# A change to a kernel

A Trainium2 kernel in raw Bass. Each change is traced through the code before it is run; then its result is given, and at the end why.

## The inputs

From the reference program:

~~~python
D_MODEL = 1024
BATCH = 1
SEQ = 1024
DEPTH = 1
SSM_GROUP = 16
SSM_GROUPS = 32
SSM_WIDTH = SSM_GROUP * SSM_GROUPS
SSM_STATE = 64
HEAD_DIM = 64
HEADS_PER_GROUP = 8
ATTN_PATTERNS = ((128, 1), (512, 4), (2048, 16))
N_ATTN_GROUPS = 3
ATTN_WIDTH = HEADS_PER_GROUP * HEAD_DIM
QKV_WIDTH = N_ATTN_GROUPS * ATTN_WIDTH
QBLK = 128
IN_WIDTH = SSM_WIDTH + 3 * QKV_WIDTH + 2 * D_MODEL
SPLIT_POINTS = (SSM_WIDTH, SSM_WIDTH + QKV_WIDTH, SSM_WIDTH + 2 * QKV_WIDTH,
                SSM_WIDTH + 3 * QKV_WIDTH, SSM_WIDTH + 3 * QKV_WIDTH + D_MODEL)
N_EXPERTS = 64
TOP_K = 8
N_EXPERT_GROUPS = 8
TOPK_GROUPS = 4
EXPERT_HIDDEN = 256
SHARED_HIDDEN = 256
ROUTED_SCALE = 2.5
DISPATCH_BLK = 128
LN_EPS = 1e-5
DEEPNORM_ALPHA = (2 * DEPTH) ** 0.25
DEEPNORM_BETA = (8 * DEPTH) ** -0.25
kernel_name = "s5_dilated_attn_gated_moe_deepnorm"
~~~

The reference program's inputs, by name, type and shape:

~~~text
x: float32 [1, 1024, 1024]
w_in: float32 [1, 1024, 7168]
b_in: float32 [1, 7168]
ssm_lam_re: float32 [1, 32, 64]
ssm_lam_im: float32 [1, 32, 64]
ssm_log_dt: float32 [1, 32]
ssm_b_re: float32 [1, 32, 64, 16]
ssm_b_im: float32 [1, 32, 64, 16]
ssm_c_re: float32 [1, 32, 16, 64]
ssm_c_im: float32 [1, 32, 16, 64]
ssm_d: float32 [1, 32, 16]
w_glu: float32 [1, 512, 512]
w_br_ssm: float32 [1, 512, 1024]
w_br_attn: float32 [1, 512, 1024]
w_out: float32 [1, 1024, 1024]
ln1_g: float32 [1, 1024]
ln1_b: float32 [1, 1024]
router_w: float32 [1, 1024, 64]
router_bias: float32 [1, 64]
exp_w_gate: float32 [1, 64, 1024, 256]
exp_w_up: float32 [1, 64, 1024, 256]
exp_w_down: float32 [1, 64, 256, 1024]
sh_w_gate: float32 [1, 1024, 256]
sh_w_up: float32 [1, 1024, 256]
sh_w_down: float32 [1, 256, 1024]
ln2_g: float32 [1, 1024]
ln2_b: float32 [1, 1024]
~~~

## The kernel

This version passes the check below. Parts that the changes do not touch are left out, as marked.

~~~python
from contextlib import ExitStack
import numpy as np
import concourse.bass as bass
from concourse import mybir
F32 = mybir.dt.float32
F32R = mybir.dt.float32r
BF16 = mybir.dt.bfloat16
FP16 = mybir.dt.float16
I32 = mybir.dt.int32
ALU = mybir.AluOpType
ACT = mybir.ActivationFunctionType
AX = mybir.AxisListType
P = 128
D = 1024
L = 1024
KD = D // P
NT = L // P
SSM_W, SSM_C, SSM_G, SSM_N = 512, 16, 32, 64
PAIRS = SSM_G // 2
T = 8
NCH = L // T
KP0 = (T - 1) * SSM_C
NG, NH, DH = 3, 8, 64
HP = NH // 2
# ... lines 25 to 27 left out
NB_COL = IN_W // P
ROW = DH + 2
NE, EH = 64, 256
TOPK = 8
CAP = 160
# ... lines 33 to 40 left out
        self.eng, self.sem, self.base, self.n = eng, sem, 0, 0
# ... lines 42 to 50 left out
        self.before, self.n, self.per_turn = self.base + self.n, 0, per_turn
# ... lines 52 to 55 left out
def mm3(eng, out, lh, ll, rh, rl, first, last):
    eng.matmul(out, lh, rh, start=first, stop=False, skip_group_check=True)
    eng.matmul(out, lh, rl, start=False, stop=False, skip_group_check=True)
    return eng.matmul(out, ll, rh, start=False, stop=last, skip_group_check=True)
# ... lines 60 to 67 left out
    def sb(self, name, shape, dt=F32):
        return self.stack.enter_context(self.nc.sbuf_tensor(name, shape, dt))
    def ps(self, name, shape, dt=F32):
        return self.stack.enter_context(self.nc.psum_tensor(name, shape, dt))
    def sem(self, name):
        self.sems.append(self.nc.alloc_semaphore(name))
        return self.sems[-1]
def constants(nc, m):
    c = {}
    c["ident"] = m.sb("ident", [P, P])
# ... lines 78 to 84 left out
        ident, band, pair = (c[n][:, :] for n in ("ident", "mask_band", "mask_pair"))
# ... lines 86 to 141 left out
    for part in (6.28125, 1.9350051879882812e-3, 3.0199159819e-7):
# ... lines 143 to 189 left out
class FirstWeights:
    RAW, WR, TURNS = 3, 2, NG * HP
    def __init__(self, m, io):
        self.raw = m.sb("w_raw_first", [P, 2048])
        self.hi, self.lo = m.sb("w_hi_first", [P, 1024], F32R), m.sb("w_lo_first", [P, 1024], F32R)
        self.v_raw = m.sb("v_w_raw", [P, self.RAW, 512])
        by_k = lambda t: t.rearrange("p (k n) -> p k n", k=KD)
        self.qk_raw, self.both = by_k(self.raw[:, 0:1024]), self.raw[:, 1024:2048].rearrange("p (a b) -> p a b", a=4)
# ... lines 198 to 201 left out
        self.hi_made, self.lo_made = m.sem("qkw_hi_made"), m.sem("qkw_lo_made")
        self.k_pad_stored = m.sem("k_pad_stored")
        self.w_d = io["w_in"][0].rearrange("(q k) n -> q k n", k=KD)
# ... lines 205 to 207 left out
    def load(self, sp):
        sp.dma_start(self.qk_raw, self.columns(0)).then_inc(self.ld_qk, 16)
        sp.dma_start(self.k_first, self.columns(1)).then_inc(self.ld_k0, 16)
        for n in range(self.RAW):
            sp.dma_start(self.v_raw[:, n, :], self.w_d[:, n, C_V:C_V + 512]).then_inc(self.ld_v[n], 16)
    def split_hi(self, act):
        act.wait_ge(self.ld_qk, 16)
        act.activation(self.q_hi, self.qk_raw, ACT.Copy, scale=-LO).then_inc(self.hi_made, 1)
    def split_lo(self, dve):
        dve.wait_ge(self.hi_made, 1)
        dve.scalar_tensor_tensor(out=self.q_lo, in0=self.qk_raw, scalar=-LO, in1=self.q_hi.bitcast(F32),
                                 op0=ALU.mult, op1=ALU.subtract).then_inc(self.lo_made, 1)
def mixer_input(nc, m, cst, io, xT_hi, xT_lo, keep, scr, first):
    with ExitStack() as stack:
        a = Memory(nc, stack)
        x_tok = keep["x_tok"]
        RAW, WR = 4, 2
# ... lines 225 to 233 left out
        b_raw = a.sb("b_raw", [P, 2, PAIRS, SSM_C])
# ... lines 235 to 237 left out
        c_pow = a.sb("c_pow", [P, 2, PAIRS, T + 1, SSM_C])
# ... lines 239 to 247 left out
        w_stage = a.sb("w_stage", [P, 2, 2, P])
        w_prod = a.sb("w_prod", [P, 4, 2, P])
# ... lines 250 to 256 stand in the diff
        ld_x = [a.sem(f"ld_x{j}") for j in range(NT)]
        ld_dt, dt_ready, ld_lam, lam_copied = (a.sem(n) for n in ("ld_dt", "dt_ready", "ld_lam", "lam_copied"))
# ... lines 259 to 266 left out
        cpow_ready, zero_ready = a.sem("cpow_ready"), a.sem("zero_ready")
        staged, turned, copied_u, copied_w = a.sem("s5_staged"), a.sem("s5_turned"), a.sem("s5_ut"), a.sem("s5_wt")
        k_done, k_copied, v_done, v_copied = a.sem("s5_k"), a.sem("s5_kc"), a.sem("s5_v"), a.sem("s5_vc")
        ut_kept, stored, kd_ready = a.sem("s5_ut_kept"), a.sem("mi_stored"), a.sem("kd_ready")
        ident = cst["ident"]
        x_d = io["x"][0].rearrange("(p s) d -> p s d", s=NT)
        w_d = io["w_in"][0].rearrange("(q k) n -> q k n", k=KD)
        b_row = io["b_in"]
        TURNS = SSM_G // 4
# ... lines 276 to 281 left out
        def split_hi(act, n):
            act.wait_ge(ld_w[n % RAW], 16 * (n // RAW + 1))
            half, k = divmod(n - WR, KD)
            if k == KD - 1 and half >= 0:
                act.wait_ge(u_done, 4 * (half + 1))
            elif half >= 0:
                act.wait_ge(w_used, (KD - 1) * half + k + 1)
            act.activation(w_hi[:, n % WR, :], w_raw[:, n % RAW, :], ACT.Copy).then_inc(w_hi_made, 1)
# ... lines 290 to 314 left out
        with nc.Block() as block:
            @block.sync
            def _(sp):
# ... lines 318 to 334 left out
                sp.dma_start(d_row[:, :, :], io["ssm_d"].rearrange("o g c -> o (g c)").broadcast_to((SSM_C, SSM_G * SSM_C))
                             .rearrange("p (g c) -> p g c", c=SSM_C)).then_inc(ld_par, 16)
                sp.dma_start(bias_u[:, :], b_row[:, 0:SSM_W].broadcast_to((P, SSM_W))).then_inc(ld_bias, 16)
                for n in range(RAW, 2 * KD):
# ... lines 339 to 351 stand in the diff
                pool.memset(zeros[:, :], 0.0).then_inc(zero_ready, 1)
                pool.memset(b_pad[:, :, :, :], 0.0).then_inc(zero_ready, 1)
# ... lines 354 to 469 left out
            def _(dve):
                ch = Chain(dve, dve_ch)
                def split_lo(n):
                    dve.wait_ge(w_hi_made, n + 1)
                    dve.tensor_tensor(w_lo[:, n % WR, :], w_raw[:, n % RAW, :], w_hi[:, n % WR, :].bitcast(F32),
                                      ALU.subtract).then_inc(w_lo_made, 1)
# ... lines 476 to 532 left out
                    dve.tensor_copy(keep["states"][:, :, bass.ds(2 * it, 2), 1:NCH + 1],
                                    ps_v.rearrange("p a r k -> p r a k")).then_inc(v_copied, 1)
# ... lines 535 to 543 left out
                dve.wait_ge(k_copied, TURNS)
# ... lines 545 to 548 left out
class LateBuffers:
    def __init__(self, nc):
        with ExitStack() as stack:
# ... lines 552 to 575 stand in the diff
        with ExitStack() as stack:
            t = Memory(nc, stack)
            t.sb(name + "_below", [P, offset // 4])
            return t.sb(name, shape, dt)
def attention(nc, m, cst, io, xT_hi, xT_lo, keep, scr, first, late, merged):
    with ExitStack() as stack:
        a = Memory(nc, stack)
        RAW, WR = 3, 2
        NBLK, NU, TURNS = 8, 16, NG * HP
        GU = NU * HP
# ... lines 586 to 597 left out
        both = first.both
# ... lines 599 to 602 left out
        ps_all = a.ps("ps_mixer", [P, 8, 512])
        ps_st, ps_o, ps_p = ps_all[:, 0:4, :], ps_all[:, 4:6, :], ps_all[:, 6:8, :]
        ld_vw, ld_bv, v_done = first.ld_v, a.sem("ld_bv"), a.sem("v_done")
        ld_qk, ld_k0 = first.ld_qk, first.ld_k0
        vw_hi_made, vw_lo_made, vw_used, v_evac = a.sem("vw_hi_made"), a.sem("vw_lo_made"), a.sem("vw_used"), a.sem("v_evac")
        qk_hi_made, qk_lo_made = first.hi_made, first.lo_made
        bias_ready, pads_ready = a.sem("q_bias_ready"), a.sem("k_low_pads")
        proj_done, proj_hi, proj_lo, k_twice = a.sem("proj_done"), a.sem("proj_hi"), a.sem("proj_lo"), a.sem("k_twice")
        s_ready, m_ready, p_ready = a.sem("scores_ready"), a.sem("max_ready"), a.sem("probs_ready")
        t_ready = a.sem("turned_ready")
        tc_even, tc_odd = a.sem("probs_T_even"), a.sem("probs_T_odd")
        o_ready, o_evac = a.sem("o_ready"), a.sem("o_evac")
        stored = [a.sem("o_stored_0"), a.sem("o_stored_1")]
        scan_sem, scan_done = a.sem("scan_chain"), a.sem("scan_done")
# ... lines 617 to 626 stand in the diff
        rows_of = lambda h2: slice(64 * h2, 64 * h2 + 64)
# ... lines 628 to 639 left out
        def block_cols(g, blk, before=False):
# ... lines 641 to 711 left out
        def sp_load_qk(sp, n):
            sp.wait_ge(qk_lo_made, n if n > 2 else 1)
            sp.dma_start(qk_raw, first.columns(n)).then_inc(ld_qk, 16)
# ... lines 715 to 820 left out
        def pe_values(pe, w):
            h, blk, h2 = unit(w)
            g, hp = divmod(h, HP)
            pe.wait_ge((tc_even, tc_odd)[w % 2], w // 2 + 1)
            if w % GU == 0:
# ... lines 826 to 831 stand in the diff
                                v_cur[:, kb, P * hp + DH * h2:P * hp + DH * h2 + DH],
                                start=(j == 0), stop=(j == len(blocks) - 1))
            ins.then_inc(o_ready, 1)
# ... lines 835 to 838 left out
        def pe_units(pe, g):
            last = GU * (g + 1)
            for w in range(GU * g, last):
                h, u = divmod(w, NU)
                pe_score(pe, w)
# ... lines 844 to 851 stand in the diff
                    pe_values(pe, w - 2)
            more = g + 1 < NG
# ... lines 854 to 880 left out
        def dve_values(dve, w):
            h, blk, h2 = unit(w)
            dve.wait_ge(o_ready, w + 1)
            dve.tensor_copy(o_stage[:, blk, ROW * h2:ROW * h2 + DH], ps_o[:, w % 2, 0:DH]).then_inc(o_evac, 1)
        def dve_units(dve, g, chw):
            for w in range(GU * g, GU * (g + 1) + 2):
                h, u = divmod(w, NU)
                own = w < GU * (g + 1)
                if own:
                    dve_max(dve, w)
                if GU * g <= w - 1 < GU * (g + 1) and (w - 1) % 2:
# ... lines 892 to 897 stand in the diff
                if n >= 0 and at == 2 and n < HALVES - 1:
                    dve_weights(dve, chw, n)
                if own and h + 1 < TURNS:
                    if u in (2, 6, 10, 14):
                        dve_low(dve, h + 1, u // 8, u // 4 % 2)
                    if u == 1:
# ... lines 904 to 909 stand in the diff
            h, blk, h2 = unit(w)
            n, at = width(w), ROW * h2 + DH
            act.wait_ge(m_ready, w + 1)
            act.activation(probs[:, w % 2, 0:n], probs[:, w % 2, 0:n], ACT.Exp, scale=-1.0,
                           bias=o_stage[:, blk, at + 1:at + 2],
                           accum_out=o_stage[:, blk, at:at + 1]).then_inc(p_ready, 1)
        def act_turned(act, w):
            n = width(w)
            act.wait_ge(t_ready, w + 1)
            if w >= 2:
                act.wait_ge(o_ready, w - 1)
            act.activation(probs_T[:, 0, 0:n], ps_st[:, 2, 0:n], ACT.Copy).then_inc(tc_even, 1)
        def act_units(act, g):
            for w in range(GU * g, GU * (g + 1) + 1):
                h, u = divmod(w, NU)
# ... lines 925 to 932 stand in the diff
                if n >= 0 and at == 0 and n < HALVES - 1:
                    act_shift(act, n)
                if own and h + 1 < TURNS:
                    if u == 0:
                        act_split(act, 2 * h + 3)
                    if u in (1, 5, 9, 13):
# ... lines 939 to 944 stand in the diff
            hp, half = divmod(n, 2)
            return hp, half, NU * (2 * HP + hp) + 8 * (half + 1)
        def sp_load_prev(sp, n):
            hp, half, _ = half_of(n)
            if n == 0:
                sp.wait_ge(v_evac, NBLK * NG)
            if n >= 2:
                sp.wait_ge(y_stored[n % 2], 32 * (n // 2))
            for g in range(NG - 1):
                for j in range(2):
                    sp.wait_ge(stored[j], 16 * (HP * g + hp + 1))
                sp.dma_start(late.prev[:, n % 2, :, g, :],
                             scr["att"][g].rearrange("(p s) c -> p s c", s=NT)[:, 4 * half:4 * half + 4, 2 * ROW * hp:2 * ROW * hp + 2 * ROW]
                             ).then_inc(ld_prev[n % 2], 16)
        def sp_store_y(sp, n):
            hp, half, _ = half_of(n)
            sp.wait_ge(y_ready, n + 1)
            rows = scr["y"].rearrange("(p s) (h c) -> p s h c", s=NT, c=DH)
# ... lines 963 to 1001 stand in the diff
            w = late.wts[:, n % 2, :]
            three = lambda at: w[:, at:at + 24].rearrange("p (b g h) -> p b g h", b=4, g=3)
# ... lines 1004 to 1034 left out
        def pool_merge(pool, ch, n):
# ... lines 1036 to 1039 left out
            pool.wait_ge(o_evac, units)
            flat = prev.rearrange("p b g (h c) -> p b (g h) c", c=ROW)[:, :, :, 0:DH]
            ch.do(pool.tensor_tensor(own, own, wts[:, :, 2].unsqueeze(3).broadcast_to((P, 4, 2, DH)), ALU.mult))
            ch.do(pool.tensor_tensor(flat, flat, wts[:, :, 0:2].rearrange("p b g h -> p b (g h)").unsqueeze(3).broadcast_to((P, 4, 4, DH)), ALU.mult))
            ch.do(pool.tensor_tensor(flat[:, :, 0:2], flat[:, :, 0:2], own, ALU.add))
# ... lines 1045 to 1051 stand in the diff
        (y_hi, y_lo), (ya_hi, ya_lo) = late.y2, late.ya
        rhs = ((xT_hi, xT_lo), (xT_hi, xT_lo), late.y2, late.ya)
        ld_m, hi_made, lo_made, done = ([a.sem(f"m_{n}_{what}") for n in NAMES] for what in ("ld", "hi", "lo", "done"))
        gate_bias_ready, sig_made, prod_made, out_made, added = a.sem("m_gate_bias_ready"), [a.sem("m_sig0"), a.sem("m_sig1")], a.sem("m_prod_made"), a.sem("m_out"), a.sem("m_added")
        ld_glu, glu_hi_made, glu_lo_made = a.sem("ld_glu"), a.sem("glu_hi_made"), a.sem("glu_lo_made")
        gelu_made, y_turned, y_hi_made, y_lo_made = a.sem("gelu_made"), a.sem("y_turned"), a.sem("y_hi_made"), a.sem("y_lo_made")
# ... lines 1058 to 1103 stand in the diff
            hp = LAST_ORDER[i]
            for j in range(2):
                sp.wait_ge(y_stored[j], 32 * (hp + 1))
            if i >= 2:
# ... lines 1108 to 1114 stand in the diff
            for i in (2, 3):
                sp_load_y(sp, i)
            for w in (2, 3):
                sp.wait_ge(lo_made[w], 1)
# ... lines 1119 to 1127 left out
        def pe_product(pe, w, h):
            for k in range(KS[w]):
                ins = mm3(pe, bank(BANK[w] + h), hi[w][:, k, :], lo[w][:, k, :], rhs[w][0][:, k, half(h)], rhs[w][1][:, k, half(h)],
                          k == 0, k == KS[w] - 1)
            ins.then_inc(done[w], 1)
# ... lines 1133 to 1138 left out
        def pe_turn_heads(pe, i):
            pe.wait_ge(ld_y[i % 2], 16 * (i // 2 + 1))
            if i:
                pe.wait_ge(ya_lo_made, 2 * i)
            for f in range(2):
# ... lines 1144 to 1166 stand in the diff
                    pe.wait_ge(z_sig, n - 1)
                c, cols = n % 4, half(n // 4)
                for k in range(4):
# ... lines 1170 to 1185 stand in the diff
                pe_product(pe, 3, h)
            turns(pe, pe_turn)
        def split_hi(act, w, n):
            act.wait_ge(ld_m[w], 16 * n)
            act.activation(hi[w][:, :, :], raw[w], ACT.Copy).then_inc(hi_made[w], 1)
        def split_lo(dve, w, n):
            dve.wait_ge(hi_made[w], n)
            dve.tensor_tensor(lo[w][:, :, :], raw[w], hi[w][:, :, :].bitcast(F32), ALU.subtract).then_inc(lo_made[w], 1)
# ... lines 1194 to 1196 left out
        def act_turn(act, j, more):
            act.wait_ge(gate_bias_ready, j + 1)
            for w in range(4):
                if w < 2:
                    for h in range(2):
                        act.wait_ge(prod_made if w == 0 else added, 2 * j if w == 0 else j)
                        act_gate(act, w, j, h)
                if more:
                    act.wait_ge(done[w], 2 * j + 2)
                    split_hi(act, w, j + 2)
        def act_heads(act, i):
# ... lines 1208 to 1240 stand in the diff
                if n >= 4:
                    if n == 8:
                        act.wait_ge(z_done, 8)
                    act.wait_ge(y2_made, n - 3)
# ... lines 1245 to 1252 stand in the diff
                    act_gate(act, w, 0, h)
            for w in (1, 2, 3):
                act.wait_ge(done[w], 2)
                split_hi(act, w, 2)
            turns(act, act_turn)
        def dve_heads(dve, i):
# ... lines 1259 to 1278 stand in the diff
            if more:
                split_lo(dve, 3, j + 2)
        def dve_turn(dve, j, more):
            for w in range(2):
                if more:
# ... lines 1284 to 1307 stand in the diff
                    dve.wait_ge(y2_hi_made, n - 3)
# ... lines 1309 to 1316 stand in the diff
        with nc.Block() as block:
            @block.sync
            def _(sp):
                sp_load_bias(sp, 0)
                sp_load_qk(sp, 2)
                for g in range(NG):
# ... lines 1323 to 1329 left out
                            sp_load_v(sp, n)
# ... lines 1331 to 1336 stand in the diff
            def _(pe):
# ... lines 1338 to 1431 left out
        self.raw = [[m.sb(f"w_raw_{j}{w}", [P, 2048])[:, :] for w in range(3)] for j in range(2)]
# ... lines 1433 to 1438 left out
        self.slots = m.sb("e_slots", [P, 2 * P], BF16)
# ... lines 1440 to 1452 left out
        slots, info, dummy, neg_slot, times = self.slots, self.info, self.dummy, self.neg_slot, self.times
# ... lines 1454 to 1517 left out
        rows = lambda s: x_in[slot_of[s]]
# ... lines 1519 to 1525 left out
        hi, lo = [part_w(w_hi, i) for i in range(2)], [part_w(w_lo, i) for i in range(2)]
# ... lines 1527 to 1529 left out
        raw = [whole(sh_raw), whole(w_raw)]
# ... lines 1531 to 1578 left out
        stored = [a.sem(f"x1_stored{j}") for j in range(4)]
        ld_back = [a.sem(f"ld_x1_{j}") for j in range(4)]
        acc_out = it.acc_out
        ident = cst["ident"]
# ... lines 1583 to 1818 left out
                def split_hi(w, out, src, sem):
                    act.wait_ge(sem, 16)
                    act.activation(out, src, ACT.Copy).then_inc(sh_hi_made, 1)
# ... lines 1822 to 1893 left out
                def split_lo(w, out, src, high):
                    dve.wait_ge(sh_hi_made, w + 1)
                    tt(out, src, high.bitcast(F32), ALU.subtract).then_inc(sh_lo_made, 1)
# ... lines 1897 to 2039 left out
        raw, x_main, x_rest, idx, gate_new, ld, gathered = it.raw, it.x_main, it.x_rest, it.idx, it.gate_new, it.ld, it.gathered
        hi = [a.sb(f"w_hi_{j}", [P, 2048], F32R) for j in range(2)]
        lo = [a.sb(f"w_lo_{j}", [P, 2048], F32R) for j in range(2)]
# ... lines 2043 to 2053 left out
        (hi_made, lo_made, gu_done, silu_made, h_ready, h_hi_made, h_made, turned, x_by_act, x_by_dve, y_done, y_evac, idx_kept, dve_idx_sem) = (
            a.sem("ex_" + n) for n in
            ("hi", "lo", "gu", "silu", "h", "h_hi", "h_lo", "turned", "x_act", "x_dve", "y_done", "y_evac", "idx_kept", "dve_idx"))
        scattered = [a.sem("scattered_0"), a.sem("scattered_1")]
        ident = cst["ident"]
# ... lines 2059 to 2074 left out
                def load(n, j):
                    e = sp.value_load(it.item_e[0:1, bass.ds(n, 1)], min_val=0, max_val=NE - 1)
                    for w in range(3):
                        if w < DOWN:
                            sp.wait_ge(gu_done, 4 * (n - 2) + 2 * w + 2)
                        if w == DOWN:
                            sp.wait_ge(lo_made, 2 * (n - 2) + 2)
                            sp.wait_ge(y_done, 3 * (n - 2) + 1)
                        if w == DOWN:
                            sp.dma_start(d3(raw[j][w]).unsqueeze(1), src[w][:, bass.ds(e, 1), :, :]).then_inc(ld[j][w], 16)
                        else:
                            sp.dma_start(raw[j][w].unsqueeze(1), src[w][:, bass.ds(e, 1), :]).then_inc(ld[j][w], 16)
# ... lines 2087 to 2168 left out
                def split_hi(j, uses):
                    act.wait_ge(ld[j][DOWN], 16 * uses)
                    for piece in range(2):
                        act.activation(piece_of(hi[j], piece), piece_of(raw[j][DOWN], piece), ACT.Copy).then_inc(hi_made, 1)
# ... lines 2173 to 2206 left out
                def split_lo(n, j):
                    for piece in range(2):
                        dve.wait_ge(hi_made, 2 * n + piece + 1)
                        tt(piece_of(lo[j], piece), piece_of(raw[j][DOWN], piece), piece_of(hi[j], piece).bitcast(F32),
                           ALU.subtract).then_inc(lo_made, 1)
# ... lines 2212 to 2254 left out
        rows = a.sb("ln2_rows", [P, NT, D])
# ... lines 2256 to 2260 left out
        part = lambda s, j: agg[:, s, j:j + 1]
        ld = [a.sem(f"ld_acc{s}") for s in range(NT)]
        eps_ready, first_var, summed, centred, squared, root, ready, stored = (
            a.sem("ln2_" + n) for n in ("eps", "first_var", "summed", "centred", "squared", "root", "ready", "stored"))
# ... lines 2265 to 2330 left out
        merged = m.sb("merged", [P, KD, L])
# ... lines 2332 to 2338 left out
                xT_hi, xT_lo = b.sb("xT_hi", [P, KD, L], F32R), b.sb("xT_lo", [P, KD, L], F32R)
                late = LateBuffers(nc)
                keep["states"] = b.sb("states", [P, 2, PAIRS, NCH + 1])
# ... lines 2342 to 2347 left out
        it = ItemRows(m, merged, scr)
# ... lines 2349 to 2352 left out
def kernel(**inputs):
# ... lines 2354 to 2356 left out
    arrays, io = {}, {}
    for name, value in inputs.items():
        arr = np.ascontiguousarray(value)
# ... lines 2360 to 2366 stand in the diff
           "x1": nc.dram_tensor("scr_x1", (L + CAP, D), F32).ap(),
           "acc": nc.dram_tensor("scr_acc", (L + CAP, D), F32).ap()}
# ... lines 2369 to 2371 left out
~~~

## The check

Each version is built for the chip and then run in the instruction-level simulator with its race detector on. The run must end, and the outputs must be finite and agree with the reference within bounds. A version can fail by a data race, a semaphore race, a deadlock, NaN or inf, wrong values, a read of memory that it has not written, or a refusal by the build. The simulator fills memory that was never written with NaN and refuses most reads of bytes that still belong to an earlier tile. The race detector takes semaphore waits and drains, with what follows from them, as order. Queue order serves between TensorE's matmuls and transposes, except in the row-tile case below; on another engine it does not order a compute instruction's write after an earlier compute instruction's read, whatever the distance. It also counts as data races, when nothing orders them, two engines on one PSUM bank and 32-partition quadrant, reads included; two matmuls from different row tiles of one tiling mode into one bank and quadrant; and two Pool instructions in which different Q7 cores both read or both write the same 16 partitions, the cores being counted from each operand's start partition. A wait on an engine's compute instruction covers its earlier compute instructions. Most reads of SBUF or PSUM bytes last written under another tensor's name are refused, padding included.

## Change 1, to the kernel above

~~~diff
--- before.py
+++ after.py
@@ -250,7 +250,7 @@
         b_pad = a.sb("b_pad", [P, 4, 2, SSM_C])
         ut_stage = a.sb("ut_stage", [P, 4, P])
         wt_stage = a.sb("wt_stage", [P, 2, 2, P])
-        zeros = a.sb("k_zeros", [SSM_C, (T - 1) * SSM_C])
+        zeros = a.sb("k_zeros", [P, P])
         d_row = a.sb("d_row", [SSM_C, SSM_G, SSM_C])
         ps_x = a.ps("ps_x", [P, 4, 512])
         ps_u = a.ps("ps_u", [P, NT // 2, 2, 256])
@@ -339,13 +339,20 @@
                     load_w(n)
                 sp.wait_ge(w_lo_made, 2 * KD)
                 first.load(sp)
+                sp.wait_ge(zero_ready, 1)
+                sp.dma_start(scr["k_pad"][:, :, 0:KP0], zeros[0:SSM_C, 0:KP0].unsqueeze(1).broadcast_to((SSM_C, SSM_G, KP0))).then_inc(stored, 16)
+                for g2 in range(2):
+                    rows = slice(64 * g2, 64 * g2 + 64)
+                    sp.dma_start(scr["c_op"][rows, :, P * (1 - g2):P * (1 - g2) + P], zeros[rows, :].unsqueeze(1).broadcast_to((64, 2 * PAIRS, P))
+                                 ).then_inc(stored, 16)
                 sp.wait_ge(cpow_ready, 1)
-                sp.dma_start(scr["c_pow"], c_pow[:, :, :, :, :].rearrange("p a b c d -> p (a b c d)")).then_inc(stored, 16)
-                sp.wait_ge(zero_ready, 1)
-                sp.dma_start(scr["k_pad"][:, :, 0:KP0], zeros[:, :].unsqueeze(1).broadcast_to((SSM_C, SSM_G, KP0))).then_inc(stored, 16)
+                for g2 in range(2):
+                    rows = slice(64 * g2, 64 * g2 + 64)
+                    sp.dma_start(scr["c_op"][rows, :, P * g2:P * g2 + P],
+                                 c_pow[rows, :, :, 1:T + 1, :].rearrange("p r a t c -> p (r a) (t c)")).then_inc(stored, 16)
                 sp.wait_ge(kd_ready, 1)
                 sp.dma_start(scr["k_pad"][:, :, KP0:KP0 + P], k_resp[:, :, :]).then_inc(first.k_pad_stored, 16)
-                sp.wait_ge(stored, 32)
+                sp.wait_ge(stored, 16 * 5)
             @block.gpsimd
             def _(pool):
                 cst["write"](pool)
@@ -552,24 +559,25 @@
             t = Memory(nc, stack)
             both = lambda name, k, n=P: [t.sb(f"{name}_{part}", [P, k, n], F32R) for part in ("hi", "lo")]
             self.sig = t.sb("m_sig", [P, 2, L])
-            gs = both("m_gs", KD)
+            ba = both("m_ba", 4)
+            b_raw = t.sb("m_b_raw", [P, 2, 4, P])
             t.sb("late_gap", [P, 96])
             gs_raw = t.sb("m_gs_raw", [P, KD, P])
-            bs, ba = both("m_bs", 4), both("m_ba", 4)
-            b_raw = t.sb("m_b_raw", [P, 2, 4, P])
+            bs = both("m_bs", 4)
+            gs = both("m_gs", KD)
             ga_raw = t.sb("m_ga_raw", [P, KD, P])
-            self.y2, self.ya = both("y2", 4, L), both("ya", 4, L)
+            self.y2 = both("y2", 4, L)
+            ya_hi = t.sb("ya_hi", [P, 4, L], F32R)
             ga = both("m_ga", KD)
+            self.ya = [ya_hi, t.sb("ya_lo", [P, 4, L], F32R)]
             self.bias = t.sb("m_bias", [P, 2])
             self.hi, self.lo = ([t_[part] for t_ in (gs, ga, bs, ba)] for part in range(2))
             self.raw = [gs_raw[:, :, :], ga_raw[:, :, :], b_raw[:, 0, :, :], b_raw[:, 1, :, :]]
         self.y_att = [self.sig[:, w, :].rearrange("p (s c) -> p s c", s=NT) for w in range(2)]
         self.glu_hi = self.at(nc, 70016, "glu_hi", [P, 4, SSM_W], F32R)
-        self.glu_raw = self.at(nc, 78208, "glu_raw", [P, 4, SSM_W])
-        self.glu_lo = self.at(nc, 86400, "glu_lo", [P, 4, SSM_W], F32R)
-        half = [P, 2, PAIRS // 2, (T + 1) * SSM_C]
-        self.c_pow = [self.at(nc, 24960, "c_pow_0", half), self.at(nc, 63872, "c_pow_1", half)]
-        self.k_op = [self.at(nc, 88448, "k_op_0", [P, SSM_G // 2, P]), self.at(nc, 73088, "k_op_1", [P, SSM_G // 2, P])]
+        self.glu_lo = self.at(nc, 78208, "glu_lo", [P, 4, SSM_W], F32R)
+        raw = [self.at(nc, 63872, "glu_raw", [P, 3, SSM_W]), self.at(nc, 94592, "glu_raw_last", [P, 1, SSM_W])]
+        self.glu_raw = [raw[k // 3][:, k % 3, :] for k in range(4)]
         self.prev = self.at(nc, 96640, "att_prev", [P, 2, NT // 2, NG - 1, 2 * ROW])
         self.wts = self.at(nc, 105088, "att_wts", [P, 2, 112])
     def at(self, nc, offset, name, shape, dt=F32):
@@ -617,10 +625,13 @@
         ld_prev, y_stored = ([a.sem(f"{n}{j}") for j in range(2)] for n in ("ld_prev", "y_stored"))
         shift_ready, exp_ready, wts_ready, o_used, y_ready, wts_sem, parts_sem = (
             a.sem("mg_" + n) for n in ("shift", "exp", "wts", "o_used", "y_ready", "wts_chain", "parts_chain"))
-        ld_c, ld_k = ([a.sem(f"ld_{n}{j}") for j in range(2)] for n in ("cpow", "kop"))
+        ld_op, kop_made = [a.sem("ld_op0"), a.sem("ld_op1")], a.sem("kop_made")
         s5_done, s5_evac = a.sem("s5_done"), a.sem("s5_evac")
         y_raw, y_tok, y_T = keep["ut_all"], keep["u_tok"], merged[:, 0:4, :]
         HALVES = 2 * HP
+        s5_op = first.v_raw[:, :, :].rearrange("p a b -> p (a b)").rearrange("p (j n) -> p j n", j=2)
+        PAIR_AT = (7, 15, 19, 23, 27, 31, 33, 36, 38, 41, 44, 46, 49, 51, 53, 55)
+        LATE = 16 * (HP - 1)
         ident = cst["ident"]
         w_d = io["w_in"][0].rearrange("(q k) n -> q k n", k=KD)
         b_d = io["b_in"]
@@ -826,6 +837,8 @@
                 pe.wait_ge(v_evac, NBLK * (g + 1))
             if w >= 2:
                 pe.wait_ge(o_evac, w - 1)
+            if w - GU * (NG - 1) in PAIR_AT:
+                pe.wait_ge(s5_evac, PAIR_AT.index(w - GU * (NG - 1)) + 1)
             blocks = [block_before(g, blk), blk] if has_before(g, blk) else [blk]
             for j, kb in enumerate(blocks):
                 ins = pe.matmul(ps_o[:, w % 2, 0:DH], probs_T[:, w % 2, P * j:P * j + P],
@@ -844,8 +857,10 @@
                 if projected(h, u):
                     turn, step = projected(h, u)
                     pe_project(pe, step, turn)
-                if h == TURNS - 1 and u >= 2:
-                    pe_s5(pe, range(2 * (u - 2), 2 * (u - 1)) if u < 14 else range(4 * (u - 8), 4 * (u - 7)))
+                if g == NG - 1 and w - GU * g in PAIR_AT:
+                    pe_s5(pe, PAIR_AT.index(w - GU * g))
+                if h == TURNS - 1 and u >= 8:
+                    pe_first_gate(pe, u - 8)
                 if w - 1 >= GU * g:
                     pe_turn_probs(pe, w - 1)
                 if w - 2 >= GU * g:
@@ -892,6 +907,8 @@
                     dve_turned(dve, w - 1)
                 if w - 2 >= GU * g:
                     dve_values(dve, w - 2)
+                if g == NG - 1 and w - GU * g in PAIR_AT:
+                    dve_s5(dve, PAIR_AT.index(w - GU * g))
                 n, at = divmod(w - GU * (NG - 1) - 9, 8)
                 if n >= 0 and at == 0 and n < HALVES:
                     dve_shift(dve, chw, n)
@@ -904,6 +921,12 @@
                         dve_split(dve, 2 * h + 3)
                     if u == 9 and h + 2 < TURNS:
                         dve_split(dve, 2 * h + 4)
+                    if u == 9 and h + 2 == TURNS:
+                        split_lo(dve, 0, 1)
+                if own and h + 1 == TURNS and u in (11, 12, 13, 14):
+                    dve_glu(dve, u - 11)
+                if own and h + 1 == TURNS and u == 15:
+                    split_lo(dve, 1, 1)
                 if own and h % HP == HP - 1 and h + 1 < TURNS and u in (5, 8):
                     dve_split_v(dve, 2 * KD * (g + 1) + u // 8)
         def act_exp(act, w):
@@ -925,8 +948,6 @@
                 own = w < GU * (g + 1)
                 if own:
                     act_exp(act, w)
-                if own and h == TURNS - 1 and (u in (4, 6, 8, 10, 12, 14, 15)):
-                    act_s5(act, (u - 4) // 2 if u < 15 else 6)
                 if w - 1 >= GU * g and (w - 1) % 2 == 0:
                     act_turned(act, w - 1)
                 n, at = divmod(w - GU * (NG - 1) - 10, 8)
@@ -939,6 +960,13 @@
                         act_high(act, h + 1, u // 8, u // 4 % 2)
                     if u == 8 and h + 2 < TURNS:
                         act_split(act, 2 * h + 4)
+                    if u == 8 and h + 2 == TURNS:
+                        act.wait_ge(proj_done, 4 * (TURNS - 1) + 2)
+                        split_hi(act, 0, 1)
+                if own and h + 1 == TURNS and u in (10, 11, 12, 13):
+                    act_glu(act, u - 10)
+                if own and h + 1 == TURNS and u == 14:
+                    split_hi(act, 1, 1)
                 if own and h % HP == HP - 1 and h + 1 < TURNS and u in (4, 7):
                     act_split_v(act, 2 * KD * (g + 1) + u // 7)
         def half_of(n):
@@ -963,39 +991,40 @@
             for h2 in range(2):
                 sp.dma_start(rows[:, 4 * half:4 * half + 4, 2 * hp + h2, :],
                              late.prev[:, n % 2, :, 0, ROW * h2:ROW * h2 + DH]).then_inc(y_stored[n % 2], 16)
-        def sp_load_s5(sp, half, what):
-            pairs, groups = slice(PAIRS // 2 * half, PAIRS // 2 * (half + 1)), slice(SSM_G // 2 * half, SSM_G // 2 * (half + 1))
-            if what == "c":
-                sp.dma_start(late.c_pow[half][:, :, :, :].rearrange("p r a w -> p r (a w)"),
-                             scr["c_pow"].rearrange("p (r a w) -> p r a w", r=2, a=PAIRS)[:, :, pairs, :]
-                             .rearrange("p r a w -> p r (a w)")).then_inc(ld_c[half], 16)
-                return
+        def sp_expand_k(sp):
+            sp.wait_ge(first.k_pad_stored, 16)
             for t in range(T):
-                sp.dma_start(late.k_op[half][SSM_C * t:SSM_C * t + SSM_C, :, :],
-                             scr["k_pad"][:, groups, KP0 - SSM_C * t:KP0 - SSM_C * t + P]).then_inc(ld_k[half], 16)
-        def pe_s5(pe, groups):
-            for g in groups:
-                half, it = g // 16, g // 4
-                if g % 16 == 0:
-                    pe.wait_ge(ld_c[half], 16)
-                    pe.wait_ge(ld_k[half], 16 * T)
-                if g == 0:
-                    pe.wait_ge(scan_done, 1)
-                if g % 4 == 0 and it:
-                    pe.wait_ge(s5_evac, it)
-                pair, rows = g // 2, slice(64 * (g % 2), 64 * (g % 2) + 64)
-                at = 256 * (it % 2) + P * (g // 2 % 2)
-                out = ps_p[:, g % 2, at:at + P]
-                pe.matmul(out, y_raw[:, P * g:P * g + P], late.k_op[half][:, g % 16, :], start=True, stop=False)
-                for part in range(2):
-                    ins = pe.matmul(out, keep["states"][rows, part, pair, 0:NCH], late.c_pow[half][rows, part, pair % 8, SSM_C:(T + 1) * SSM_C],
-                                    start=False, stop=(part == 1))
-                if g % 4 == 3:
-                    ins.then_inc(s5_done, 1)
-        def act_s5(act, it):
-            act.wait_ge(s5_done, it + 1)
-            act.activation(y_raw[:, 512 * it:512 * it + 512].rearrange("p (a g x) -> p a g x", a=2, g=2),
-                           ps_p[:, :, 256 * (it % 2):256 * (it % 2) + 256].rearrange("p g (a x) -> p a g x", a=2), ACT.Copy).then_inc(s5_evac, 1)
+                sp.dma_start(scr["k_op"][SSM_C * t:SSM_C * t + SSM_C, :, :],
+                             scr["k_pad"][:, :, KP0 - SSM_C * t:KP0 - SSM_C * t + P]).then_inc(kop_made, 16)
+        def sp_load_op(sp, p):
+            if p == 0:
+                sp.wait_ge(kop_made, 16 * T)
+            if p >= 2:
+                sp.wait_ge(s5_done, p - 1)
+            slot = s5_op[:, p % 2, :]
+            sp.dma_start(slot[:, 0:2 * P].rearrange("p (g x) -> p g x", g=2), scr["k_op"][:, 2 * p:2 * p + 2, :]).then_inc(ld_op[p % 2], 16)
+            sp.dma_start(slot[:, 2 * P:6 * P].rearrange("p (r x) -> p r x", r=2),
+                         scr["c_op"].rearrange("p (r a) x -> p r a x", r=2)[:, :, p, :]).then_inc(ld_op[p % 2], 16)
+        def pe_s5(pe, p):
+            w = GU * (NG - 1) + PAIR_AT[p] - 2
+            pe.wait_ge(ld_op[p % 2], 32 * (p // 2 + 1))
+            pe.wait_ge(o_evac, w - 1)
+            if p == 0:
+                pe.wait_ge(scan_done, 1)
+            slot, out = s5_op[:, p % 2, :], ps_o[:, w % 2, 2 * P:4 * P]
+            for part in range(2):
+                pe.matmul(out, keep["states"][:, part, p, 0:NCH], slot[:, 2 * P * (part + 1):2 * P * (part + 2)],
+                          start=(part == 0), stop=False, skip_group_check=True)
+            for g2 in range(2):
+                g = 2 * p + g2
+                ins = pe.matmul(out[:, P * g2:P * g2 + P], y_raw[:, P * g:P * g + P], slot[:, P * g2:P * g2 + P],
+                                start=False, stop=(g2 == 1), skip_group_check=True)
+            ins.then_inc(s5_done, 1)
+        def dve_s5(dve, p):
+            w = GU * (NG - 1) + PAIR_AT[p] - 2
+            dve.wait_ge(s5_done, p + 1)
+            dve.wait_ge(o_ready, w + 1)
+            dve.tensor_copy(y_raw[:, 2 * P * p:2 * P * p + 2 * P], ps_o[:, w % 2, 2 * P:4 * P]).then_inc(s5_evac, 1)
         by_head = lambda t: t.rearrange("p b (h c) -> p b h c", c=ROW)
         by_group = lambda t: t.rearrange("p b g (h c) -> p b g h c", c=ROW)
         def weights(n):
@@ -1045,7 +1074,7 @@
             pool.sem_inc(o_used, 1)
             ch.do(pool.tensor_tensor(flat[:, :, 0:2], flat[:, :, 0:2], flat[:, :, 2:4], ALU.add))
             pool.sem_inc(y_ready, 1)
-        LAST_ORDER = (2, 3, 0, 1)
+        LAST_ORDER = (0, 1, 2, 3)
         NAMES = ("gs", "ga", "bs", "ba")
         KS, BANK = (KD, KD, 4, 4), (6, 4, 2, 0)
         raw, hi, lo, sig, bias = late.raw, late.hi, late.lo, late.sig, late.bias
@@ -1058,46 +1087,57 @@
         z_done, z_sig, y2_made, y2_hi_made, y2_split = (a.sem(n) for n in ("glu_z", "glu_sig", "glu_y2", "glu_y2_hi", "glu_y2_lo"))
         ld_y, ya_turned, ya_hi_made, ya_lo_made = [a.sem("ld_y0"), a.sem("ld_y1")], a.sem("ya_turned"), a.sem("ya_hi_made"), a.sem("ya_lo_made")
         z_out = y_tok.rearrange("p s c -> p (s c)").rearrange("p (k t) -> p k t", k=4)
-        tile = lambda t, s: t[:, :, s:L:NT]
+        tile = lambda t, s: t[:, :, P * s:P * s + P]
+        by_slot = lambda row, h: row.rearrange("p (t s) -> p s t", s=NT)[:, 4 * h:4 * h + 4, :]
         bank = lambda b: ps_all[:, b, :]
         four = lambda b: ps_all[:, b, :].rearrange("p (c t) -> p c t", c=4)
         part = lambda t, n: t[:, n % 4, 512 * (n // 4):512 * (n // 4) + 512]
         half = lambda h: slice(512 * h, 512 * h + 512)
-        tokens_of_head = lambda t, hp, f: t[:, hp, :].rearrange("p (t s) -> p s t", s=NT)[:, 4 * f:4 * f + 4, :]
+        tokens_of_head = lambda t, hp, f: t[:, hp, half(f)]
         w_in = io["w_in"][0].rearrange("(q k) n -> q k n", k=KD)
         src = (lambda j: w_in[:, :, bass.ds(C_GS + P * j, P)], lambda j: w_in[:, :, bass.ds(C_GA + P * j, P)],
                lambda j: io["w_br_ssm"][0].rearrange("(c p) n -> p c n", p=P)[:, :, bass.ds(P * j, P)],
                lambda j: io["w_br_attn"][0].rearrange("(c p) n -> p c n", p=P)[:, :, bass.ds(P * j, P)])
         def sp_last_group(sp):
-            sp_load_prev(sp, 0)
-            sp_load_prev(sp, 1)
-            for n in range(HALVES):
-                m_qk = 2 * TURNS - 4 + n
-                if m_qk < 2 * TURNS:
-                    sp_load_qk(sp, m_qk)
-                if n == 4:
-                    sp.wait_ge(proj_done, 4 * (TURNS - 1) + 2)
-                    sp.wait_ge(vw_lo_made, 2 * KD * NG)
-                    sp.wait_ge(first.k_pad_stored, 16)
-                    sp_load_s5(sp, 0, "c")
-                    sp.wait_ge(proj_done, 4 * TURNS)
-                    sp_load_s5(sp, 0, "k")
+            for n in range(2):
+                sp_load_prev(sp, n)
+            for p in range(2):
+                sp_load_op(sp, p)
+            for w in range(GU):
+                if w in (1, 9, 17, 25):
+                    sp_load_qk(sp, 2 * TURNS - 4 + w // 8)
+                if w == LATE - 15:
                     sp.wait_ge(qk_lo_made, 2 * TURNS)
                     load(sp, 0, 0)
-                if n == 5:
+                if w in PAIR_AT and PAIR_AT.index(w) + 2 < PAIRS:
+                    sp_load_op(sp, PAIR_AT.index(w) + 2)
+                if w == LATE:
+                    sp.wait_ge(proj_done, 4 * TURNS)
                     sp.wait_ge(s_ready, NU * (TURNS - 1))
-                    sp_load_s5(sp, 1, "c")
-                    sp_load_s5(sp, 1, "k")
-                if n == 6:
-                    sp.wait_ge(s5_done, 4)
-                    for w in (1, 2, 3):
-                        load(sp, w, 0)
-                    sp.wait_ge(s5_done, 8)
-                    sp.dma_start(late.glu_raw[:, :, :], io["w_glu"][0].rearrange("(c p) n -> p c n", p=P)).then_inc(ld_glu, 16)
-                    sp_load_y(sp, 0)
-                sp_store_y(sp, n)
-                if n + 2 < HALVES:
-                    sp_load_prev(sp, n + 2)
+                    sp_load_glu(sp)
+                if w == PAIR_AT[-1]:
+                    sp.wait_ge(s5_done, PAIRS)
+                    for n in (1, 2, 3):
+                        load(sp, n, 0)
+                if w % 8 == 6 and w >= 14:
+                    n = w // 8 - 1
+                    sp_store_y(sp, n)
+                    if n + 2 < HALVES:
+                        sp_load_prev(sp, n + 2)
+            for i in range(2):
+                sp_load_y(sp, i)
+            sp_store_y(sp, HALVES - 1)
+        def sp_load_glu(sp):
+            w_d = io["w_glu"][0].rearrange("(c p) n -> p c n", p=P)
+            for k in range(4):
+                sp.dma_start(late.glu_raw[k], w_d[:, k, :]).then_inc(ld_glu, 16)
+        def act_glu(act, k):
+            if k == 0:
+                act.wait_ge(ld_glu, 64)
+            act.activation(late.glu_hi[:, k, :], late.glu_raw[k], ACT.Copy).then_inc(glu_hi_made, 1)
+        def dve_glu(dve, k):
+            dve.wait_ge(glu_hi_made, k + 1)
+            dve.tensor_tensor(late.glu_lo[:, k, :], late.glu_raw[k], late.glu_hi[:, k, :].bitcast(F32), ALU.subtract).then_inc(glu_lo_made, 1)
         def load(sp, w, j):
             sp.dma_start(raw[w], src[w](j)).then_inc(ld_m[w], 16)
         def sp_load_y(sp, i):
@@ -1108,7 +1148,6 @@
                 sp.wait_ge(ya_turned, 2 * (i - 1))
             sp.dma_start(late.y_att[i % 2], scr["y"].rearrange("(p s) c -> p s c", s=NT)[:, :, P * hp:P * hp + P]).then_inc(ld_y[i % 2], 16)
         def sp_tail(sp):
-            sp_load_y(sp, 1)
             for w in (0, 1):
                 sp.wait_ge(lo_made[w], 1)
                 load(sp, w, 1)
@@ -1144,23 +1183,34 @@
                 for c in range(4):
                     ins = pe.transpose(ps_all[:, f, P * c:P * c + P], late.y_att[i % 2][:, 4 * f + c, :], ident[:, :])
                 ins.then_inc(ya_turned, 1)
+        def pe_first_gate(pe, k):
+            if k == 0:
+                pe.wait_ge(lo_made[0], 1)
+            for h in range(2):
+                ins = mm3(pe, bank(BANK[0] + h), hi[0][:, k, :], lo[0][:, k, :], xT_hi[:, k, half(h)], xT_lo[:, k, half(h)], k == 0, k == KD - 1)
+                if k == KD - 1:
+                    ins.then_inc(done[0], 1)
+        def pe_turn_slot(pe, s):
+            pe.wait_ge(gelu_made, s + 1)
+            if s >= 4:
+                pe.wait_ge(y_lo_made, s - 3)
+            for c in range(4):
+                ins = pe.transpose(ps_all[:, s % 4, P * c:P * c + P], y_tok[:, s, P * c:P * c + P], ident[:, :])
+            ins.then_inc(y_turned, 1)
         def pe_tail(pe):
-            pe.wait_ge(lo_made[0], 1)
-            pe.wait_ge(s5_evac, SSM_G // 4)
-            for h in range(2):
-                pe_product(pe, 0, h)
-            pe.wait_ge(m_ready, GU * NG)
-            for s in range(NT):
-                pe.wait_ge(gelu_made, s + 1)
-                if s >= 4:
-                    pe.wait_ge(y_lo_made, s - 3)
-                for c in range(4):
-                    ins = pe.transpose(ps_all[:, s % 4, P * c:P * c + P], y_tok[:, s, P * c:P * c + P], ident[:, :])
-                ins.then_inc(y_turned, 1)
             pe.wait_ge(lo_made[1], 1)
             pe.wait_ge(o_evac, GU * NG)
-            pe_product(pe, 1, 0)
-            pe.wait_ge(glu_lo_made, 1)
+            pe.wait_ge(s5_evac, PAIRS)
+            pe.wait_ge(m_ready, GU * NG)
+            for k in range(KD):
+                for h in range(2):
+                    ins = mm3(pe, bank(BANK[1] + h), hi[1][:, k, :], lo[1][:, k, :], xT_hi[:, k, half(h)], xT_lo[:, k, half(h)], k == 0, k == KD - 1)
+                    if k == KD - 1:
+                        ins.then_inc(done[1], 1)
+                if k >= 1:
+                    pe_turn_slot(pe, k - 1)
+            pe_turn_slot(pe, NT - 1)
+            pe.wait_ge(glu_lo_made, 4)
             pe.wait_ge(y_lo_made, NT)
             for n in range(8):
                 if n >= 2:
@@ -1170,16 +1220,15 @@
                     ins = mm3(pe, bank(2 + n % 2), late.glu_hi[:, k, P * c:P * c + P], late.glu_lo[:, k, P * c:P * c + P],
                               y_hi[:, k, cols], y_lo[:, k, cols], k == 0, k == 3)
                 ins.then_inc(z_done, 1)
-                if n in (1, 3):
-                    pe_turn_heads(pe, n // 2)
-            pe_turn_heads(pe, 2)
-            pe_product(pe, 1, 1)
-            pe_turn_heads(pe, 3)
+                if n == 1:
+                    pe_turn_heads(pe, 0)
             pe.wait_ge(lo_made[2], 1)
-            pe.wait_ge(y2_split, 8)
             pe.wait_ge(z_sig, 8)
             for h in range(2):
+                pe.wait_ge(y2_split, 4 * h + 4)
                 pe_product(pe, 2, h)
+                pe_turn_heads(pe, h + 1)
+            pe_turn_heads(pe, 3)
             pe.wait_ge(lo_made[3], 1)
             pe.wait_ge(ya_lo_made, 8)
             for h in range(2):
@@ -1208,33 +1257,23 @@
             hp = LAST_ORDER[i]
             for f in range(2):
                 act.wait_ge(ya_turned, 2 * i + f + 1)
-                act.activation(tokens_of_head(ya_hi, hp, f), four(f), ACT.Copy).then_inc(ya_hi_made, 1)
+                act.activation(tokens_of_head(ya_hi, hp, f), bank(f), ACT.Copy).then_inc(ya_hi_made, 1)
         def act_tail(act):
-            act_s5(act, SSM_G // 4 - 1)
-            split_hi(act, 0, 1)
             act_shift(act, HALVES - 1)
-            act.wait_ge(s5_evac, SSM_G // 4)
+            act.wait_ge(s5_evac, PAIRS)
             act.wait_ge(o_ready, GU * NG)
             for s in range(NT):
                 act.activation(y_tok[:, s, :].rearrange("p (g c) -> p g c", c=SSM_C),
                                y_raw.rearrange("p (g t c) -> p t g c", t=T, c=SSM_C)[:, s], ACT.Gelu_apprx_tanh).then_inc(gelu_made, 1)
-            def tiles(at):
-                for s in range(at, at + 4):
-                    act.wait_ge(y_turned, s + 1)
-                    act.activation(tile(y_hi, s), four(s % 4), ACT.Copy).then_inc(y_hi_made, 1)
             act.wait_ge(s_ready, GU * NG)
-            tiles(0)
-            act.wait_ge(ld_glu, 16)
-            act.activation(late.glu_hi[:, :, :], late.glu_raw[:, :, :], ACT.Copy).then_inc(glu_hi_made, 1)
-            tiles(4)
-            act.wait_ge(y_stored[1], 32 * HP)
-            split_hi(act, 1, 1)
+            act.wait_ge(s5_done, PAIRS)
+            for s in range(NT):
+                act.wait_ge(y_turned, s + 1)
+                act.activation(tile(y_hi, s), four(s % 4), ACT.Copy).then_inc(y_hi_made, 1)
             for n in range(12):
                 if n < 8:
                     act.wait_ge(z_done, n + 1)
                     act.activation(part(z_out, n), bank(2 + n % 2), ACT.Sigmoid).then_inc(z_sig, 1)
-                if n in (1, 3):
-                    act_heads(act, n // 2)
                 if n == 2:
                     act.wait_ge(done[0], 2)
                     split_hi(act, 0, 2)
@@ -1245,8 +1284,8 @@
                     act.activation(part(y_hi, n - 4), part(y_T, n - 4), ACT.Copy).then_inc(y2_hi_made, 1)
                 if n in (5, 7):
                     split_hi(act, 2 + n // 6, 1)
-            act_heads(act, 2)
-            act_heads(act, 3)
+            for i in range(HP):
+                act_heads(act, i)
             act.wait_ge(gate_bias_ready, 1)
             for w in range(2):
                 for h in range(2):
@@ -1259,20 +1298,21 @@
             hp = LAST_ORDER[i]
             for f in range(2):
                 dve.wait_ge(ya_hi_made, 2 * i + f + 1)
-                dve.tensor_tensor(tokens_of_head(ya_lo, hp, f), four(f), tokens_of_head(ya_hi, hp, f).bitcast(F32), ALU.subtract).then_inc(ya_lo_made, 1)
+                dve.tensor_tensor(tokens_of_head(ya_lo, hp, f), bank(f), tokens_of_head(ya_hi, hp, f).bitcast(F32), ALU.subtract).then_inc(ya_lo_made, 1)
         def dve_products(dve, j, more):
             whole = merged[:, bass.ds(j, 1), :].rearrange("p o t -> p (o t)")
-            out = lambda h: merged[:, bass.ds(j, 1), half(h)].rearrange("p o t -> p (o t)")
+            slots = lambda h: bank(h).rearrange("p (s t) -> p s t", s=4)
+            dve.wait_ge(sig_made[0], 2 * j + 2)
             for h in range(2):
                 dve.wait_ge(done[2], 2 * j + h + 1)
-                dve.wait_ge(sig_made[0], 2 * j + h + 1)
-                dve.tensor_tensor(out(h), bank(BANK[2] + h), sig[:, 0, half(h)], ALU.mult).then_inc(prod_made, 1)
+                out = merged[:, bass.ds(j, 1), :].rearrange("p o (t s) -> p (o s) t", s=NT)[:, 4 * h:4 * h + 4, :]
+                dve.tensor_tensor(out, slots(BANK[2] + h), by_slot(sig[:, 0, :], h), ALU.mult).then_inc(prod_made, 1)
             if more:
                 split_lo(dve, 2, j + 2)
+            dve.wait_ge(sig_made[1], 2 * j + 2)
             for h in range(2):
                 dve.wait_ge(done[3], 2 * j + h + 1)
-                dve.wait_ge(sig_made[1], 2 * j + h + 1)
-                dve.tensor_tensor(sig[:, 1, half(h)], bank(BANK[3] + h), sig[:, 1, half(h)], ALU.mult).then_inc(out_made, 1)
+                dve.tensor_tensor(by_slot(sig[:, 1, :], h), slots(BANK[3] + h), by_slot(sig[:, 1, :], h), ALU.mult).then_inc(out_made, 1)
             dve.wait_ge(out_made, 2 * j + 2)
             dve.wait_ge(prod_made, 2 * j + 2)
             dve.tensor_tensor(whole, whole, sig[:, 1, :], ALU.add).then_inc(added, 1)
@@ -1284,24 +1324,18 @@
                     split_lo(dve, w, j + 2)
             dve_products(dve, j, more)
         def dve_tail(dve, chw):
-            split_lo(dve, 0, 1)
             dve_weights(dve, chw, HALVES - 1)
             dve.wait_ge(gelu_made, NT)
+            dve.wait_ge(glu_lo_made, 4)
             for s in range(NT):
                 dve.wait_ge(y_hi_made, s + 1)
                 dve.tensor_copy(tile(y_T, s), four(s % 4))
                 dve.tensor_tensor(tile(y_lo, s), four(s % 4), tile(y_hi, s).bitcast(F32), ALU.subtract).then_inc(y_lo_made, 1)
-                if s == 4:
-                    dve.wait_ge(glu_hi_made, 1)
-                    dve.tensor_tensor(late.glu_lo[:, :, :], late.glu_raw[:, :, :], late.glu_hi[:, :, :].bitcast(F32), ALU.subtract).then_inc(glu_lo_made, 1)
-            split_lo(dve, 1, 1)
             dve.wait_ge(y_lo_made, NT)
             for n in range(12):
                 if n < 8:
                     dve.wait_ge(z_sig, n + 1)
                     dve.tensor_tensor(part(y_T, n), part(y_T, n), part(z_out, n), ALU.mult).then_inc(y2_made, 1)
-                if n in (1, 3):
-                    dve_heads(dve, n // 2)
                 if n == 2:
                     split_lo(dve, 0, 2)
                 if n >= 4:
@@ -1309,8 +1343,8 @@
                     dve.tensor_tensor(part(y_lo, n - 4), part(y_T, n - 4), part(y_hi, n - 4).bitcast(F32), ALU.subtract).then_inc(y2_split, 1)
                 if n in (5, 7):
                     split_lo(dve, 2 + n // 6, 1)
-            dve_heads(dve, 2)
-            dve_heads(dve, 3)
+            for i in range(HP):
+                dve_heads(dve, i)
             split_lo(dve, 1, 2)
             dve_products(dve, 0, True)
             turns(dve, dve_turn)
@@ -1331,6 +1365,8 @@
                     if g < NG - 1:
                         for h in range(HP * g, HP * (g + 1)):
                             sp_turn(sp, h)
+                            if h == 1:
+                                sp_expand_k(sp)
                 sp_last_group(sp)
                 sp_tail(sp)
             @block.tensor
@@ -2360,7 +2396,8 @@
         arrays["in_" + name] = arr
         io[name] = nc.dram_tensor("in_" + name, arr.shape, mybir.dt.from_np(arr.dtype), kind="ExternalInput").ap()
     out = nc.dram_tensor("out_0", (1, L, D), F32, kind="ExternalOutput").ap()
-    scr = {"c_pow": nc.dram_tensor("scr_c_pow", (P, 2 * PAIRS * (T + 1) * SSM_C), F32).ap(),
+    scr = {"c_op": nc.dram_tensor("scr_c_op", (P, 2 * PAIRS, 2 * P), F32).ap(),
+           "k_op": nc.dram_tensor("scr_k_op", (P, SSM_G, P), F32).ap(),
            "k_pad": nc.dram_tensor("scr_k_pad", (SSM_C, SSM_G, KP0 + P), F32).ap(),
            "att": nc.dram_tensor("scr_att", (NG - 1, L, NH * ROW), F32).ap(),
            "y": nc.dram_tensor("scr_y", (L, NH * DH), F32).ap(),
~~~

### Trace

1. The hunks in order.
   - `zeros` grows to [P, P].
   - Mixer sync queue: `c_op` is stored as zeros plus data, and `stored` is waited at 80.
   - `LateBuffers`: `ba`, `b_raw`, `bs`, `gs`, `ga`, `ya` are reordered; `glu_raw` is split in two; `c_pow`/`k_op` tiles are gone.
   - New `ld_op`, `kop_made`, `s5_op` (a view of `first.v_raw`), `PAIR_AT`, `LATE`=48.
   - `pe_values` gains a wait on `s5_evac`; `pe_units`, `dve_units`, `act_units` gain the S5 pairs, glu splits, gate splits and `pe_first_gate`.
   - `pe_s5`/`dve_s5` now work in `ps_o` columns 256:512 (banks 4, 5) instead of `ps_p` (banks 6, 7).
   - `sp_last_group` runs per unit; `LAST_ORDER` becomes 0..3.
   - Tail: slot-major layout of y and ya, products permuted back, `ga` product interleaved with turns.
   - `sp_expand_k`; DRAM `c_op`, `k_op`.

2. Is `stored` counted right? The k_pad zeros are one DMA, c_op zeros two, c_op data two: five, 80, matching `16 * 5`. Zeros are [128,128] fully memset by Pool before `zero_ready` reaches 1. In c_op, rows 0-63 get data in columns 0:128 and zeros in 128:256, rows 64-127 the reverse, so every element is written once. `(r a)` merges because r steps 16·144 = 2304 and a steps 144. This counts out exactly.

3. K expansion: t=7 reads k_pad columns 0:128, t=0 reads 112:240, within KP0+P=240. It waits `k_pad_stored` at 16, and the zero part was waited on the same queue. Eight DMAs give 128 = `16 * T`, the wait in `sp_load_op(0)`. Ordered.

4. `s5_op`: 3·512 = 1536 floats, two slots of 768 = 6·128. Is `v_raw` free? `sp_load_prev(sp, 0)` waits `v_evac` at `NBLK * NG`, after all value weights were split and used. Slot reuse: load p waits `s5_done` at p-1, i.e. pair p-2 read. Each slot use adds 32, and PE waits `32 * (p // 2 + 1)`. Both close.

5. Late layout in bytes: sig 0, ba 8192, b_raw 12288, gap 16384, gs_raw 16768, bs 20864, gs 24960, ga_raw 33152, y2 37248, ya_hi 70016, ga 86400, ya_lo 94592, end 110976, as before. glu_hi 70016-78208, glu_lo 78208-86400, glu_raw 63872-70016 and 94592-96640 tile without overlap. `states` (16512 bytes) is overlaid by b_raw, whose load follows `sp.wait_ge(s5_done, PAIRS)`. Writes to gs hi follow `proj_done` 46, the old condition for 24960. The attention tensors that lie at 81280-88448 are declared in left-out lines, so glu_lo's earlier write there cannot be settled.

6. Does the sync queue deadlock? Load p+2 is issued at `PAIR_AT[p]` and needed at `PAIR_AT[p+2]`. At w=33 it waits `qk_lo_made` 24, made by DVE at local step 33, which needs pair 6, loaded at w=27. At w=48 it waits `s_ready` 176, issued by PE at local step 47; pair 14, loaded at w=49+, is needed at 53... index 12 (w=49) loads pair 14. The store at w=46 needs `y_ready` 5, from DVE step 43. No cycle appears.

7. `pe_s5` in the shared bank: at local step W = `PAIR_AT[p]` the output is `ps_o[:, (W-2) % 2, 256:512]`. Does the later `start=True` of `pe_values(W-2)` harm it? The Trainium skill's PSUM page says the first flag clears bits over the bank, not data. The S5 group is finished by then, so its sums remain. Inside the group, the first part matmul starts over 256 columns and the rest accumulate; correct.

8. Reuse of that bank by values: `pe_values` of unit W waits `s5_evac` at p+1 before overwriting the bank `dve_s5(p)` reads. That guards the next value matmul only.

9. Reuse by the next pair, when `PAIR_AT` steps by 2 (31→33, 36→38, 44→46, 49→51→53→55). Take 51 and 53 (p=13, 14).
   - PE step 51: `pe_s5(13)` writes unit 49's bank, 49%2 = bank index 1.
   - DVE step 51: `dve_max(51)`, `dve_values(49)` (increments `o_evac`), then `dve_s5(13)`, reading bank index 1, columns 256:512.
   - PE step 53: `pe_score(53)`, then `pe_s5(14)` for unit 51, bank index 1 again, same columns. Its waits are `ld_op[0]` and `pe.wait_ge(o_evac, w - 1)` with w = unit 51, so local count 50: units 0..49.
   
   Count 50 is met by `dve_values(49)`, which precedes `dve_s5(13)` on the DVE queue. The evacuation is not covered. The wait on `s5_evac` 14 sits in `pe_values(51)`, issued at step 53 after `pe_s5(14)`.

10. Could another wait close it? `ld_op` for pair 14 depends on `s5_done` 13, a PE count. At step 52, `pe_values(50)` waits `tc_even` from ScalarE, and `act_turned(50)` comes after `act_exp(51)`, needing only `m_ready` for 51, raised before `dve_s5(13)`. Its `o_evac` count is lower still. `pe_turn_probs(52)` comes after `pe_s5(14)` in the loop. No projection or `pe_first_gate` falls at u=3..5. `pe_score(53)` remains, whose body is left out. With scores in two banks of `ps_st` (transposed probs use index 2 or 3), reuse needs `dve_max(51)`, also before `dve_s5(13)`. A stricter wait, on `dve_max(52)`, would cover the read. Nothing printed supplies it.

11. Pairs spaced 3 or more are safer. For 33→36 the banks differ (31%2=1, 34%2=0), and for 27→31, `pe_values(27)` at step 29 has waited `s5_evac`. So the first exposure is 31→33: `pe_s5(6)` against `dve_s5(5)`.

12. Remaining tail: `y_stored` counts follow `LAST_ORDER` 0..3. Slot-major y is read back by `by_slot` with matching 4-slot halves, and `sig_made` 2j+2 covers both halves that the strided reads touch. `pe_first_gate` uses banks 6 and 7 with `done[0]` raised once per half. `ga_raw` over `v_raw` loads after `s5_done` 16. These hold.

13. Weighing: the layout and counts agree, with glu_lo's bytes unsettled. The one fault met first is the unordered overwrite of `ps_o` columns 256:512 by the next pair while DVE's copy of the previous pair has no wait before it. TensorE writing and VectorE reading one bank and quadrant is a detected race whatever the timing. An unseen strict wait in `pe_score` would be an escape. Expected result: a data race in PSUM.

Verdict before the run: it fails with a data race (chance of passing: 27 in 100).

### Result

The version failed with a data race.

~~~text
PsumBankConflict: PSUM bank conflict (core 0): PE WRITE(ps_mixer) and the earlier DVE READ(ps_mixer) both use PSUM bank 5, partitions 0-31, and nothing orders them: the earlier instruction is DVE instruction #956 and engine PE is only synchronized with DVE instructions through #955.
Prior Instruction I-9011 : DVE TensorCopy wait:S[o_ready]>=158 out=[dt.float32@merged_set+1280:[[8192, 128], [1, 256]]] in=[dt.float32@ps_mixer_set+2816:[[4096, 128], [1, 256]]]  update:S[s5_evac]++1
Current Instruction I-5125 :  PE Matmult wait:S[o_evac]>=158 out=[dt.float32@ps_mixer_set+2816:[[4096, 128], [1, 256]]] in=[dt.float32@v_w_raw_set+256:[[1536, 128], [1, 256]], dt.float32@states_set+774:[[4128, 128], [1, 128]]] start_tensor_calc=True stop_tensor_calc=False tile_size=(128, 128) tile_position=(0, 0) 
~~~

## Trying a fix

Steps 9 and 11 found this. `merged_set+1280` is pair 5 and `states_set+774` pair 6; both use `ps_mixer_set+2816`, bank 5. PE's `o_evac` 158 reaches only #955, not copy #956. `pe_s5` must wait for `s5_evac` p, covering every close pair.

~~~diff
--- before.py
+++ after.py
@@ -1009,4 +1009,6 @@
             w = GU * (NG - 1) + PAIR_AT[p] - 2
             pe.wait_ge(ld_op[p % 2], 32 * (p // 2 + 1))
+            if p:
+                pe.wait_ge(s5_evac, p)
             pe.wait_ge(o_evac, w - 1)
             if p == 0:
~~~

Count p means pairs 0 to p-1 are copied out, so the bank is free. The previous copy needs only PE work from its own, earlier step, so no wait cycle appears. Two risks may have been hidden: `glu_lo` is now written earlier over bytes whose owners are left out, and `dve_heads` overwrites `prev` without the old direct wait on `y_stored`. Both keep the chance well below certain. Chance of passing: 64 in 100.

The patched version passed the check.

The pass confirms that waiting for `s5_evac` p in `pe_s5` cures the fault; the patched version was not run on a chip. At spacings of three or more, `pe_values` has already taken the same count, so only two-step spacings gain order. There PE gives up its overlap with the previous copy. Neither forecast risk came up. The forecast's "old direct wait" was ScalarE's, `act.wait_ge(y_stored[1], 32 * HP)`, not one in `dve_heads`.

## Why change 1 failed

Two engines on one PSUM bank and quadrant must be ordered, as the check and the Trainium skill's PSUM page have it. Before the change, `pe.wait_ge(s5_evac, it)` kept the copies ahead of reuse. A chip is exposed too: an overlap raises `PSUM_COLLISION` and spoils reads, and these are the same bytes.

The trace in hindsight. The trace's forecast was right. Step 9 decided it by tracing 51→53, and step 11 named the first exposed pair, 31→33. Step 8's "That guards the next value matmul only" is false: the wait also covers later PE work, as step 11 uses for 27→31.

Step 6's "`y_ready` 5, from DVE step 43" leaves out Pool, which increments it after the weights made at that step. Step 10 on projections at u=3..5 and on score waits, and step 12's "`ga_raw` over `v_raw`", rested on left-out lines. The message settles the score-wait escape for 31→33, and the patched version shows that the check objects to nothing at glu_lo's bytes.

Step 12's "Slot-major y is read back by `by_slot`" is false: `by_slot` views the gate rows of `sig`, while y enters the products in slot order and `slots` views their PSUM results. The patched run showed no second fault.

To carry over. When an accumulation moves into a PSUM bank shared with another user, check that the wait before each new write covers the last reader of that bank, not merely an earlier instruction on the reader's queue, and try the closest spacing of a hand-written schedule such as `PAIR_AT`.
